# A change to a kernel

A Trainium2 kernel in Tile for eight cores. Each change is traced through the code before it is run; then its result is given, and at the end why.

## The inputs

From the reference program:

~~~python
D_MODEL = 1024
BATCH = 1
SEQ = 512
DEPTH = 2
CHUNK = 64
N_MIXERS = 2
N_CONV_LAYERS = (DEPTH + 1) // 2
N_SSD_LAYERS = DEPTH // 2
N_MOD = 6
EPS = 1e-6
SC_WIDTH = 3
M_EXPAND = 2
M_D_INNER = M_EXPAND * D_MODEL
M_HEAD_DIM = 64
M_N_HEADS = M_D_INNER // M_HEAD_DIM
M_N_GROUPS = 8
M_HEADS_PER_GROUP = M_N_HEADS // M_N_GROUPS
M_D_STATE = 128
M_CONV_WIDTH = 4
M_CONV_DIM = M_D_INNER + 2 * M_N_GROUPS * M_D_STATE
M_IN_DIM = M_D_INNER + M_CONV_DIM + M_N_HEADS
SSD_CHUNK = CHUNK
D_FF = -(-8 * D_MODEL // (3 * 256)) * 256
kernel_name = "hybrid_shortconv_ssd_streaming_trunk"
_drawn_inputs = setup_float32
def setup_float32(seed: int = 0) -> dict:
    key = jax.random.key(0)
    ks = jax.random.split(key, 20)
    f32 = jnp.float32
    nrm = lambda k, shape, scale: jax.random.normal(k, shape, f32) * scale
    dt_init = jnp.exp(jax.random.uniform(ks[11], (N_SSD_LAYERS, M_N_HEADS), f32,
                                         np.log(1e-3), np.log(1e-1)))
    return {
        "x": nrm(ks[0], (BATCH, SEQ, D_MODEL), 1.0),
        "c": nrm(ks[1], (BATCH, D_MODEL), 1.0),
        "ada_w": nrm(ks[2], (D_MODEL, DEPTH * N_MOD * D_MODEL), 0.5 * D_MODEL ** -0.5),
        "ada_b": nrm(ks[3], (DEPTH * N_MOD * D_MODEL,), 0.02),
        "norm_g": 1.0 + nrm(ks[4], (DEPTH, 4, D_MODEL), 0.02),
        "a_w_in": nrm(ks[5], (N_CONV_LAYERS, D_MODEL, 3 * D_MODEL), D_MODEL ** -0.5),
        "a_conv_w": nrm(ks[6], (N_CONV_LAYERS, SC_WIDTH, D_MODEL), SC_WIDTH ** -0.5),
        "a_w_out": nrm(ks[7], (N_CONV_LAYERS, D_MODEL, D_MODEL), D_MODEL ** -0.5),
        "m_w_in": nrm(ks[8], (N_SSD_LAYERS, D_MODEL, M_IN_DIM), D_MODEL ** -0.5),
        "m_conv_w": nrm(ks[9], (N_SSD_LAYERS, M_CONV_WIDTH, M_CONV_DIM), M_CONV_WIDTH ** -0.5),
        "m_conv_b": nrm(ks[10], (N_SSD_LAYERS, M_CONV_DIM), 0.02),
        "m_dt_bias": dt_init + jnp.log(-jnp.expm1(-dt_init)),
        "m_a_log": jnp.log(jax.random.uniform(ks[12], (N_SSD_LAYERS, M_N_HEADS), f32, 1.0, 16.0)),
        "m_d": 1.0 + nrm(ks[13], (N_SSD_LAYERS, M_N_HEADS), 0.1),
        "m_norm_g": 1.0 + nrm(ks[14], (N_SSD_LAYERS, M_D_INNER), 0.02),
        "m_w_out": nrm(ks[15], (N_SSD_LAYERS, M_D_INNER, D_MODEL), M_D_INNER ** -0.5),
        "f_w_in": nrm(ks[16], (DEPTH, D_MODEL, 2 * D_FF), D_MODEL ** -0.5),
        "f_w_out": nrm(ks[17], (DEPTH, D_FF, D_MODEL), D_FF ** -0.5),
    }
def setup_float32(seed=0):
    import zlib
    import numpy as np
    out = dict(_drawn_inputs(seed))
    spreads = {}
    factors = {'norm_g': 2.715, 'm_conv_b': 8.0, 'm_d': 28.264, 'm_norm_g': 42.831}
    for name, (base, spread) in spreads.items():
        noise = np.random.default_rng([zlib.crc32(name.encode()), seed]).standard_normal(out[name].shape)
        drawn = base * np.exp(spread * noise) if base else spread * noise
        out[name] = __import__('jax').numpy.asarray(drawn.astype(out[name].dtype))
    for name, factor in factors.items():
        out[name] = (out[name] * factor).astype(out[name].dtype)
    return out
def setup_inputs():
    return {k: jnp.asarray(v).astype(jnp.bfloat16) for k, v in setup_float32(0).items()}
~~~

## The kernel

This version passes the check below.

~~~python
from concourse import mybir, bass
F32 = mybir.dt.float32
BF = mybir.dt.bfloat16
I32 = mybir.dt.int32
ALU = mybir.AluOpType
ACTF = mybir.ActivationFunctionType
AX = mybir.AxisListType
G8 = [list(range(8))]
ET = mybir.EngineType
CORES = ("core_a", "core_b", "hbm")
P = 128
T = 512
NPC = 2
PT = T // NPC
ST = PT // 8
CH = 128
NCH = PT // CH
FF = 352
EPS = 1e-6
def input_shard_spec():
    return {
        "c": (None, CORES),
        "ada_w": (CORES, None),
        "a_conv_w": (None, None, CORES),
        "a_w_out": (None, CORES, None),
        "m_dt_bias": (None, CORES),
        "m_a_log": (None, CORES),
        "m_d": (None, CORES),
        "m_norm_g": (None, CORES),
        "m_w_out": (None, CORES, None),
        "f_w_out": (None, CORES, None),
    }
def kernel(tc, ins, outs):
    from contextlib import ExitStack
    nc = tc.nc
    out = outs[0]
    V, A, PE, PL, SP = nc.vector, nc.scalar, nc.tensor, nc.gpsimd, nc.sync
    with ExitStack() as es:
        es.enter_context(nc.allow_low_precision("bf16 matmul operands"))
        es.enter_context(nc.allow_non_contiguous_dma("small vectors"))
        const = es.enter_context(tc.tile_pool(name="const", bufs=1))
        wp = es.enter_context(tc.tile_pool(name="w", bufs=1))
        big = es.enter_context(tc.tile_pool(name="big", bufs=1))
        wk = es.enter_context(tc.tile_pool(name="wk", bufs=1))
        pmm = es.enter_context(tc.tile_pool(name="pmm", bufs=6, space=bass.MemoryType.PSUM))
        pch = es.enter_context(tc.tile_pool(name="pch", bufs=1, space=bass.MemoryType.PSUM))
        def mm_bank(dt=F32):
            n = 512 if dt == F32 else 1024
            return pmm.tile([P, n], dt, name="mm")
        cvec = const.tile([P, 1], BF, name="cvec")
        v1 = const.tile([96, P], BF, name="v1")
        v2 = const.tile([96, P], BF, name="v2")
        with tc.manual_schedule(engines={ET.Activation}):
            A.dma_start(out=cvec[:], in_=ins["c"][0, :].rearrange("(p o) -> p o", o=1))
            A.preload_act_table_set("natural_log_exp_and_others")
            A.dma_start(out=v1[:], in_=ins["ada_b"][:].rearrange("(j q) -> j q", q=P))
            A.dma_start(out=v2[0:64, :], in_=ins["norm_g"][:, :, :].rearrange("i n (f q) -> (i n f) q", q=P))
            A.dma_start(out=v2[64:67, :], in_=ins["a_conv_w"][0, :, :])
        pid = SP.partition_id()
        queue = []
        depth = [4]
        mixing = [False]
        def load(out, in_):
            i = SP.dma_start(out=out, in_=in_)
            if len(queue) >= depth[0]:
                tc.add_manual_dep(i.ins, queue[-depth[0]].ins.name,
                                  mybir.DependencyInfo(mybir.DependencyClass.Sync, mybir.DependencyReason.DATA),
                                  reason="short load queue")
            queue.append(i)
            if mixing[0]:
                issue_small()
        smalls = []
        def small(out, in_):
            smalls.append((out, in_))
        def issue_small():
            if smalls:
                o, i = smalls.pop(0)
                SP.dma_start(out=o, in_=i)
        for k in range(2):
            small(v2[67 + 4 * k:71 + 4 * k, :],
                         ins["m_conv_w"][0, :, bass.ds(pid * 256 + k * P, P)])
        for k in range(2):
            small(v2[75 + 4 * k:79 + 4 * k, :],
                         ins["m_conv_w"][0, :, bass.ds(pid * P + 2048 + 1024 * k, P)])
        small(v2[83:85, :], ins["m_norm_g"][0, :].rearrange("(j q) -> j q", q=P))
        cb0 = const.tile([1, 4, P], BF, name="cb0")
        small(cb0[0:1, 0:2, :],
                     ins["m_conv_b"][0:1, bass.ds(pid * 256, 256)].rearrange("o (j q) -> o j q", q=P))
        for k in range(2):
            small(cb0[0:1, 2 + k, :], ins["m_conv_b"][0:1, bass.ds(pid * P + 2048 + 1024 * k, P)])
        dtb = const.tile([P, 4], BF, name="dtb")
        small(dtb[:], ins["m_dt_bias"][0:1, :].to_broadcast([P, 4]))
        alog = const.tile([P, 4], BF, name="alog")
        small(alog[:], ins["m_a_log"][0:1, :].to_broadcast([P, 4]))
        dsk = const.tile([P, 2], BF, name="dsk")
        dv = ins["m_d"][0, :].rearrange("(b h) -> h b", h=2)
        for h in range(2):
            small(dsk[64 * h:64 * h + 64, :], dv[h:h + 1, :].to_broadcast([64, 2]))
        ada = wp.tile([P, 96, P], BF, name="ada", tag="sh1")
        adav = ins["ada_w"][:, :].rearrange("p (j q) -> p j q", q=P)
        def load_ada(lo, hi):
            for j in range(lo, hi, 8):
                load(ada[:, j:j + 8, :], adav[:, j:j + 8, :])
        xboth = wp.tile([P, 8, 1024], BF, name="xboth", tag="sh0")
        xin = xboth[:, 0:4, :]
        xn = xboth[:, 4:8, :]
        xv = ins["x"][0, :, :].rearrange("(k p) d -> p k d", p=P)
        load(xin[:, 0, :], xv[:, 0, :])
        load_ada(0, 8)
        load(xin[:, 1, :], xv[:, 1, :])
        load_ada(8, 16)
        load(xin[:, 2, :], xv[:, 2, :])
        load(xin[:, 3, :], xv[:, 3, :])
        wa = wp.tile([P, 8, 3, P], BF, name="wa")
        for b in (1, 2, 0):
            for kh in range(2):
                load(wa[:, 4 * kh:4 * kh + 4, b, :],
                             ins["a_w_in"][0, 512 * kh:512 * kh + 512, bass.ds(pid * P + b * 1024, P)].rearrange("(k p) q -> p k q", p=P))
        load_ada(16, 48)
        wao = wp.tile([P, 8, P], BF, name="wao")
        load(wao[:], ins["a_w_out"][0, :, :].rearrange("p (f q) -> p f q", q=P))
        xo = const.tile([ST * NPC, 1024], BF, name="xo")
        for q in range(NPC):
            load(xo[q * ST:(q + 1) * ST, :], ins["x"][0, bass.ds(pid * ST + q * PT, ST), :])
        load_ada(48, 96)
        wfi, wfo = [], []
        def load_ffn(i):
            w = wp.tile([P, 8, 2, FF], BF, name=f"wfi{i}")
            for kh in range(2):
                for b in range(2):
                    load(w[:, 4 * kh:4 * kh + 4, b, :],
                                 ins["f_w_in"][i, 512 * kh:512 * kh + 512, bass.ds(pid * FF + b * 2816, FF)].rearrange("(k p) q -> p k q", p=P))
            wo = wp.tile([P, 3, 1024], BF, name=f"wfo{i}")
            for k in range(2):
                load(wo[:, k, :], ins["f_w_out"][i, k * P:(k + 1) * P, :])
            load(wo[0:96, 2, :], ins["f_w_out"][i, 256:352, :])
            wfi.append(w)
            wfo.append(wo)
        mixing[0] = True
        load_ffn(0)
        depth[0] = 3
        wm = wp.tile([P, 8, 772], BF, name="wm")
        def wmcol(lo, n, off):
            for kh in range(2):
                load(wm[:, 4 * kh:4 * kh + 4, lo:lo + n],
                             ins["m_w_in"][0, 512 * kh:512 * kh + 512, bass.ds(off, n)].rearrange("(k p) q -> p k q", p=P))
        wmcol(512, 128, pid * 128 + 4096)
        wmcol(640, 128, pid * 128 + 5120)
        wmcol(768, 4, pid * 4 + 6144)
        wmcol(256, 256, pid * 256 + 2048)
        wmcol(0, 256, pid * 256)
        wmo = wp.tile([P, 2, 1024], BF, name="wmo")
        for k in range(2):
            load(wmo[:, k, :], ins["m_w_out"][0, k * P:(k + 1) * P, :])
        load_ffn(1)
        while smalls:
            issue_small()
        ident = const.tile([P, P], BF, name="ident")
        PL.memset(ident[:], 0.0)
        PL.affine_select(out=ident[:], in_=ident[:], compare_op=ALU.not_equal, fill=1.0, base=0,
                         pattern=[[-1, P]], channel_multiplier=1)
        ident8 = const.tile([P, P], BF, name="ident8")
        V.tensor_scalar(out=ident8[:], in0=ident[:], scalar1=0.125, scalar2=None, op0=ALU.mult)
        onesm = const.tile([P, P], BF, name="onesm")
        V.memset(onesm[:], 1.0 / 1024.0)
        onesf = const.tile([P, P], F32, name="onesf")
        V.memset(onesf[:], 1.0)
        onesr = const.tile([1, PT], BF, name="onesr")
        V.memset(onesr[:], 1.0)
        epsc = const.tile([P, 1], F32, name="epsc")
        V.memset(epsc[:], EPS)
        trif = const.tile([P, P], F32, name="trif")
        trib = const.tile([P, P], BF, name="trib")
        neg = const.tile([P, 4, P], BF, name="neg")
        def ssd_consts():
            PL.affine_select(out=trif[:], in_=onesf[:], compare_op=ALU.is_ge, fill=0.0, base=0,
                             pattern=[[1, P]], channel_multiplier=-1)
            PL.memset(neg[:], 0.0)
            for h in range(4):
                PL.affine_select(out=neg[:, h, :], in_=neg[:, h, :], compare_op=ALU.is_ge, fill=-1e30, base=0,
                                 pattern=[[1, P]], channel_multiplier=-1)
            V.tensor_copy(trib[:], trif[:])
        def rsqrt(dst, ms, tmp):
            A.activation(out=tmp, in_=ms, func=ACTF.Ln, bias=epsc[:])
            A.activation(out=dst, in_=tmp, func=ACTF.Exp, scale=-0.5)
        def sigmoid(t, src):
            A.activation(out=t, in_=src, func=ACTF.Exp, scale=-1.0)
            A.activation(out=t, in_=t, func=ACTF.Ln, bias=1.0)
            A.activation(out=t, in_=t, func=ACTF.Exp, scale=-1.0)
        csg = const.tile([P, 1], F32, name="csg")
        with tc.high_priority():
            sigmoid(csg[:], cvec[:])
        sc = const.tile([P, 1], BF, name="sc")
        PL.tensor_tensor(out=sc[:], in0=csg[:], in1=cvec[:], op=ALU.mult)
        vt = const.tile([P, 192], F32, name="vt")
        modt = const.tile([P, 96], F32, name="modt")
        allps = {}
        def mod_send(lo, hi):
            n = hi - lo
            pm = mm_bank()
            PE.matmul(pm[:, 0:n], lhsT=v1[:], rhs=ident8[0:96, lo:hi], start=True, stop=False)
            for j in range(lo, hi):
                PE.matmul(pm[:, j - lo:j - lo + 1], lhsT=ada[:, j, :], rhs=sc[:], start=False, stop=j == hi - 1)
            part = const.tile([P, n], F32, name=f"part{lo}")
            V.tensor_copy(part[:], pm[:, 0:n])
            allp = const.tile([P, 8, n], F32, name=f"allp{lo}")
            with tc.collective(replica_groups=G8, shared_outs=[allp[:]], sems=1, stream=f"m{lo}") as cc:
                inc = cc.remote_dma_broadcast_einops(allp[:], part[:], remote_sem=cc.sems[0], repeat="R p f -> S p R f")
                cc.wait_inc(cc.sems[0], inc, acquire=[allp[:]])
            allps[lo] = allp
        def mod_fin(lo, hi):
            allp = allps[lo]
            V.tensor_reduce(out=modt[:, lo:hi], in_=allp[:].rearrange("p r j -> p j r"), axis=AX.X, op=ALU.add)
        def mod_part(lo, hi):
            mod_send(lo, hi)
            mod_fin(lo, hi)
        def vec_transpose():
            pv = mm_bank(BF)
            PE.transpose(pv[:, 0:67], v2[0:67, :], ident[0:67, 0:67])
            V.tensor_copy(vt[:, 96:163], pv[:, 0:67])
        Sv = const.tile([P, 4, 8], F32, name="Sv")
        Gv = const.tile([P, 4, 8], F32, name="Gv")
        def modj(L, k):
            return modt[:, (L * 3 + k) * 8:(L * 3 + k + 1) * 8]
        def ng(L, post):
            o = 96 + ((L // 2) * 4 + (L % 2) * 2 + post) * 8
            return vt[:, o:o + 8]
        def mod_pre(L):
            V.scalar_tensor_tensor(out=Sv[:, L, :], in0=modj(L, 1), scalar=1.0, in1=ng(L, 0), op0=ALU.add, op1=ALU.mult)
        def mod_post(L):
            V.tensor_tensor(out=Gv[:, L, :], in0=modj(L, 2), in1=ng(L, 1), op=ALU.mult)
        hfull = [big.tile([P, 8, 8, ST], BF, name=f"h{q}") for q in range(NPC)]
        xr = [big.tile([P, 8, ST], F32, name=f"xr{q}") for q in range(NPC)]
        dga = const.tile([P, 3, P], BF, name="dga")
        ssq = const.tile([P, 4], F32, name="ssq")
        rst = const.tile([P, 4], F32, name="rst")
        rlt = const.tile([P, 4], F32, name="rlt")
        def xhat(k):
            V.tensor_scalar(out=xn[:, k, :], in0=xin[:, k, :], scalar1=rst[:, k:k + 1], scalar2=None, op0=ALU.mult)
        def flip(q):
            for fh in range(2):
                pt = mm_bank(BF)
                for i in range(4):
                    f = 4 * fh + i
                    for kk in range(2):
                        PE.transpose(pt[:, i * 256 + kk * P:i * 256 + (kk + 1) * P], xn[:, 2 * q + kk, f * P:(f + 1) * P], ident[:])
                pts[q, fh] = pt
        def first_h(q):
            for i in range(4):
                for fh in range(2):
                    f = 4 * fh + i
                    o = hin[q][fh][:, i, :]
                    s = pts[q, fh][:, i * 256:(i + 1) * 256]
                    if fh:
                        A.activation(out=o, in_=s, func=ACTF.Identity, scale=Sv[:, 0, f:f + 1], bias=modt[:, f:f + 1])
                    else:
                        V.tensor_scalar(out=o, in0=s, scalar1=Sv[:, 0, f:f + 1], scalar2=modt[:, f:f + 1],
                                        op0=ALU.mult, op1=ALU.add)
        def sqa(k):
            A.activation(out=xn[:, k, :], in_=xin[:, k, :], func=ACTF.Square, scale=1.0 / 32.0, accum_out=ssq[:, k:k + 1])
        pts = {}
        hin = [[wk.tile([P, 4, PT], BF, name=f"hi{q}{fh}", tag=f"hi{q}" if fh else f"sE{q}") for fh in range(2)] for q in range(NPC)]
        with tc.manual_schedule(engines={ET.Activation, ET.DVE, ET.PE}):
            sqa(0)
            V.scalar_tensor_tensor(out=xn[:, 1, :], in0=xin[:, 1, :], scalar=1.0 / 1024.0, in1=xin[:, 1, :],
                                   op0=ALU.mult, op1=ALU.mult, accum_out=ssq[:, 1:2])
            mod_send(0, 16)
            vec_transpose()
            rsqrt(rst[:, 0:2], ssq[:, 0:2], rlt[:, 0:2])
            sqa(2)
            sqa(3)
            xhat(0)
            xhat(1)
            flip(0)
            for k in range(3):
                V.tensor_scalar(out=dga[:, k, :], in0=ident[:], scalar1=vt[:, 160 + k:161 + k], scalar2=None, op0=ALU.mult)
            mod_fin(0, 16)
            mod_pre(0)
            first_h(0)
            rsqrt(rst[:, 2:4], ssq[:, 2:4], rlt[:, 2:4])
            xhat(2)
            xhat(3)
        def own_rows():
            pt = mm_bank(BF)
            for f in range(8):
                PE.transpose(pt[:, f * 64:(f + 1) * 64], xo[:, f * P:(f + 1) * P], ident[0:64, 0:64])
            for q in range(NPC):
                V.tensor_copy(xr[q][:], pt[:, 0:512].rearrange("p (f t) -> p f t", t=64)[:, :, q * ST:(q + 1) * ST])
        def y_partial(q, blocks):
            ys = wk.tile([P, 8, 8, ST], BF, name=f"ys{q}", tag=f"ys{q}")
            nb = len(blocks)
            pbs = {}
            passes = [range(nb)] if nb < 3 else [range(nb - 1), range(nb - 1, nb)]
            for ps in passes:
                for fp in range(4):
                    if fp not in pbs:
                        pbs[fp] = mm_bank()
                    for i in range(2):
                        f = fp * 2 + i
                        for n in ps:
                            w, rhs = blocks[n]
                            PE.matmul(pbs[fp][:, i * PT:(i + 1) * PT], lhsT=w(f), rhs=rhs,
                                      start=n == 0 and i == 0, stop=n == nb - 1 and i == 1)
                    if ps[-1] == nb - 1:
                        o = ys[:, :, 2 * fp:2 * fp + 2, :].rearrange("p r f t -> p f r t")
                        i_ = pbs[fp][:].rearrange("p (f r t) -> p f r t", f=2, t=ST)
                        if fp % 2:
                            V.tensor_copy(o, i_)
                        else:
                            A.copy(o, i_)
                    if not (fp == 3 and ps[-1] == nb - 1):
                        yield 0.27 * len(ps), 0.0
            return ys
        def a2a(q, ys):
            ya = wk.tile([P, 8, 8, ST], BF, name=f"ya{q}")
            with tc.collective(replica_groups=G8, shared_outs=[ya[:]], sems=1, stream=f"q{q}") as cc:
                inc = cc.remote_dma_broadcast_einops(
                    ya[:].rearrange("p r f t -> p r (f t)"), ys[:].rearrange("p r f t -> p r (f t)"),
                    remote_sem=cc.sems[0], rearrange="R p S e -> S p R e")
                cc.wait_inc(cc.sems[0], inc, acquire=[ya[:]])
            return ya
        def ag(q, hs):
            with tc.collective(replica_groups=G8, shared_outs=[hfull[q][:]], sems=1, stream=f"q{q}") as cc:
                inc = cc.remote_dma_broadcast_einops(
                    hfull[q][:].rearrange("p r f t -> p r (f t)"), hs[:].rearrange("p f t -> p (f t)"),
                    remote_sem=cc.sems[0], repeat="R p e -> S p R e")
                cc.wait_inc(cc.sems[0], inc, acquire=[hfull[q][:]])
        def bcf(ap):
            return ap.unsqueeze(2).to_broadcast([P, 8, ST])
        def bct(ap):
            return ap.unsqueeze(1).to_broadcast([P, 8, ST])
        def chain_body(L, q, ya):
            py = pch.tile([P, 512], F32, name=f"py{q}")
            pyv = py[:, 0:PT].rearrange("p (f t) -> p f t", t=ST)
            for s in range(8):
                PE.matmul(py[:, 0:PT], lhsT=ident[:], rhs=ya[:, s, :, :].rearrange("p f t -> p (f t)"),
                          start=s == 0, stop=s == 7)
            sq = wk.tile([P, 8, ST], BF, name=f"csq{q}")
            A.activation(out=sq[:], in_=pyv, func=ACTF.Square)
            gy = wk.tile([P, 8, ST], F32, name=f"cgy{q}")
            V.tensor_tensor(out=gy[:], in0=pyv, in1=bcf(Gv[:, L, :]), op=ALU.mult)
            yield 1.05, 0.7
            ms = py[:, PT:PT + ST]
            for f in range(8):
                PE.matmul(ms, lhsT=onesm[:], rhs=sq[:, f, :], start=f == 0, stop=f == 7)
            rl = wk.tile([P, ST], F32, name=f"crl{q}")
            rs = wk.tile([P, ST], F32, name=f"crs{q}")
            rsqrt(rs[:], ms, rl[:])
            t1 = wk.tile([P, 8, ST], F32, name=f"ct1{q}")
            V.tensor_tensor(out=t1[:], in0=gy[:], in1=bct(rs[:]), op=ALU.mult)
            if L == 3:
                xb = wk.tile([P, 8, ST], BF, name=f"cxb{q}")
                V.tensor_tensor(out=xb[:], in0=t1[:], in1=xr[q][:], op=ALU.add)
                yield 0.3, 1.8
                pt = mm_bank(BF)
                for f in range(8):
                    PE.transpose(pt[0:ST, f * P:(f + 1) * P], xb[:, f, :], ident[:])
                osd = wk.tile([ST, 1024], BF, name=f"os{q}")
                V.tensor_copy(osd[:, 0:512], pt[0:ST, 0:512])
                A.copy(osd[:, 512:1024], pt[0:ST, 512:1024])
                orc = wp.tile([ST, 8, 1024], BF, name=f"orc{q}", tag=f"sh{q}")
                with tc.collective(replica_groups=G8, shared_outs=[orc[:]], sems=1, stream=f"q{q}") as cc:
                    inc = cc.remote_dma_broadcast_einops(orc[:], osd[:], remote_sem=cc.sems[0], repeat="R p e -> S p R e")
                    cc.wait_inc(cc.sems[0], inc, acquire=[orc[:]])
                SP.dma_start(out=out[0, q * PT:(q + 1) * PT, :].rearrange("(r t) d -> t r d", t=ST), in_=orc[:])
                yield 0.9, 0.0
                return
            V.tensor_tensor(out=xr[q][:], in0=t1[:], in1=xr[q][:], op=ALU.add)
            sq2 = wk.tile([P, 8, ST], BF, name=f"csq{q}")
            A.activation(out=sq2[:], in_=xr[q][:], func=ACTF.Square)
            xs = wk.tile([P, 8, ST], F32, name=f"cgy{q}")
            V.tensor_tensor(out=xs[:], in0=xr[q][:], in1=bcf(Sv[:, L + 1, :]), op=ALU.mult)
            yield 0.3, 2.5
            ms2 = py[:, PT + ST:PT + 2 * ST]
            for f in range(8):
                PE.matmul(ms2, lhsT=onesm[:], rhs=sq2[:, f, :], start=f == 0, stop=f == 7)
            rl2 = wk.tile([P, ST], F32, name=f"crl{q}")
            rs2 = wk.tile([P, ST], F32, name=f"crs{q}")
            rsqrt(rs2[:], ms2, rl2[:])
            h1 = wk.tile([P, 8, ST], F32, name=f"ct1{q}")
            V.tensor_tensor(out=h1[:], in0=xs[:], in1=bct(rs2[:]), op=ALU.mult)
            hs = wk.tile([P, 8, ST], BF, name=f"hs{q}")
            V.tensor_tensor(out=hs[:], in0=h1[:], in1=bcf(modj(L + 1, 0)), op=ALU.add)
            ag(q, hs)
            yield 0.3, 4.5, 2 + L + q / 2
        def chain(L, q, ya):
            g = chain_body(L, q, ya)
            while True:
                with tc.high_priority():
                    try:
                        r = next(g)
                    except StopIteration:
                        return
                yield r
        def proj(dst, q, w):
            for k in range(8):
                PE.matmul(dst, lhsT=w(k), rhs=hfull[q][:, :, k, :], start=k == 0, stop=k == 7)
        def proj0(dst, q, w):
            order = (0, 4, 1, 5, 2, 6, 3, 7)
            for n, k in enumerate(order):
                PE.matmul(dst, lhsT=w(k), rhs=hin[q][k // 4][:, k % 4, :], start=n == 0, stop=n == 7)
        cv = big.tile([P, 2 + T], BF, name="cv")
        V.memset(cv[:, 0:2], 0.0)
        def conv_mixer(q):
            p1, p2 = mm_bank(), mm_bank()
            proj0(p1[:, 0:PT], q, lambda k: wa[:, k, 1, :])
            yield 1.05, 0.0
            csb = wk.tile([P, PT], BF, name=f"csb{q}")
            A.copy(csb[:], p1[:, 0:PT])
            proj0(p2[:, 0:PT], q, lambda k: wa[:, k, 2, :])
            V.tensor_tensor(out=cv[:, 2 + q * PT:2 + (q + 1) * PT], in0=p2[:, 0:PT], in1=csb[:], op=ALU.mult)
            yield 2.1, 0.0
            p3 = mm_bank()
            proj0(p3[:, 0:PT], q, lambda k: wa[:, k, 0, :])
            bsb = wk.tile([P, PT], BF, name=f"bsb{q}")
            A.copy(bsb[:], p3[:, 0:PT])
            yield 1.05, 0.0
            p4 = mm_bank()
            for k in range(3):
                PE.matmul(p4[:, 0:PT], lhsT=dga[:, k, :], rhs=cv[:, q * PT + k:q * PT + k + PT], start=k == 0, stop=k == 2)
            bu = wk.tile([P, PT], BF, name=f"bu{q}")
            V.tensor_tensor(out=bu[:], in0=p4[:, 0:PT], in1=bsb[:], op=ALU.mult)
            yield 0.4, 0.6
            return [(lambda f: wao[:, f, :], bu[:])]
        def ffn(i, q):
            gu = wk.tile([P, 3, PT], BF, name=f"gu{q}")
            for m in range(3):
                n = 128 if m < 2 else 96
                pb = mm_bank()
                proj(pb[0:n, 0:PT], q, lambda k: wfi[i][:, k, 0, m * P:m * P + n])
                yield 1.05, 0.0
                proj(pb[0:n, PT:2 * PT], q, lambda k: wfi[i][:, k, 1, m * P:m * P + n])
                th = wk.tile([P, PT], F32, name="fth", bufs=2)
                sigmoid(th[0:n, :], pb[0:n, 0:PT])
                sg = wk.tile([P, PT], F32, name="fsg", bufs=2)
                V.tensor_tensor(out=sg[0:n, :], in0=th[0:n, :], in1=pb[0:n, 0:PT], op=ALU.mult)
                V.tensor_tensor(out=gu[0:n, m, :], in0=sg[0:n, :], in1=pb[0:n, PT:2 * PT], op=ALU.mult)
                yield 1.05, 0.0 if m < 2 else 0.8
            blocks = []
            for m in range(3):
                n = 128 if m < 2 else 96
                blocks.append((lambda f, m=m, n=n: wfo[i][0:n, m, f * P:(f + 1) * P], gu[0:n, m, :]))
            return blocks
        vm = const.tile([P, 18], F32, name="vm")
        dgm = const.tile([P, 4, 4, P], BF, name="dgm")
        dgd = const.tile([P, 2, P], BF, name="dgd")
        na = const.tile([P, 4], F32, name="na")
        dskf = const.tile([P, 2], F32, name="dskf")
        pre = big.tile([P, 4, 4 + T], BF, name="pre")
        xbc = big.tile([P, 4, T], BF, name="xbc")
        state = big.tile([P, 4, 64], F32, name="state")
        stateb = big.tile([P, 4, 64], BF, name="stateb")
        def ssd_setup():
            pv = mm_bank(BF)
            PE.transpose(pv[:, 0:85], v2[0:85, :], ident[0:85, 0:85])
            V.tensor_copy(vm[:], pv[:, 67:85])
            for b in range(4):
                for k in range(4):
                    V.tensor_scalar(out=dgm[:, b, k, :], in0=ident[:], scalar1=vm[:, 4 * b + k:4 * b + k + 1],
                                    scalar2=None, op0=ALU.mult)
            V.tensor_copy(dskf[:], dsk[:])
            for b in range(2):
                V.tensor_scalar(out=dgd[:, b, :], in0=ident[:], scalar1=dskf[:, b:b + 1], scalar2=None, op0=ALU.mult)
            A.activation(out=na[:], in_=alog[:], func=ACTF.Exp)
            V.tensor_scalar(out=na[:], in0=na[:], scalar1=-1.0, scalar2=None, op0=ALU.mult)
            V.memset(pre[:, :, 0:3], 0.0)
        def ssd(q):
            t0 = q * PT
            n = 4 * NCH
            def wt(name, shape, dt=F32):
                return wk.tile(shape, dt, name=f"{name}{q}")
            hc = wk.tile([P, 8, PT], BF, name="hc", tag=f"ys{q}")
            for r in range(NCH):
                V.tensor_copy(hc[:, :, r * CH:(r + 1) * CH].rearrange("p f (r t) -> p f r t", t=ST),
                              hfull[q][:, 4 * r:4 * r + 4, :, :].rearrange("p r f t -> p f r t"))
            def pair(b2):
                pb = mm_bank()
                for i in range(2):
                    b = 2 * b2 + i
                    proj(pb[:, i * PT:(i + 1) * PT], q, lambda k: wm[:, k, 256 + b * P:256 + (b + 1) * P])
                for i in range(2):
                    o = pre[:, 2 * b2 + i, 3 + t0:3 + t0 + PT]
                    (A.copy if i else V.tensor_copy)(o, pb[:, i * PT:(i + 1) * PT])
            pair(1)
            yield 2.1, 0.0
            pd = mm_bank()
            for c in range(NCH):
                for k in range(8):
                    PE.matmul(pd[:, 4 * c:4 * c + 4], lhsT=hc[:, k, c * CH:(c + 1) * CH], rhs=wm[:, k, 768:772], start=k == 0, stop=k == 7)
            dx = wt("sdx", [P, NCH, 4])
            V.tensor_tensor(out=dx[:], in0=pd[:, 0:n].rearrange("p (c h) -> p c h", h=4),
                            in1=dtb[:].unsqueeze(1).to_broadcast([P, NCH, 4]), op=ALU.add)
            ab = wt("sab", [P, NCH, 4])
            V.scalar_tensor_tensor(out=ab[:], in0=dx[:], scalar=-1.0, in1=dx[:], op0=ALU.mult, op1=ALU.max)
            A.activation(out=ab[:], in_=ab[:], func=ACTF.Exp, scale=-1.0)
            A.activation(out=ab[:], in_=ab[:], func=ACTF.Ln, bias=1.0)
            dt = wt("sdt", [P, NCH, 4])
            V.scalar_tensor_tensor(out=dt[:], in0=dx[:], scalar=1e-30, in1=ab[:], op0=ALU.max, op1=ALU.add)
            ldt = wt("sldt", [P, n])
            A.activation(out=ldt[:], in_=dt[:].rearrange("p c h -> p (c h)"), func=ACTF.Ln)
            da = wt("sda", [P, NCH, 4])
            V.tensor_tensor(out=da[:], in0=dt[:], in1=na[:].unsqueeze(1).to_broadcast([P, NCH, 4]), op=ALU.mult)
            dah = wt("sdah", [P, NCH, 4], BF)
            V.tensor_copy(dah[:], da[:])
            dal = wt("sdal", [P, NCH, 4], BF)
            V.tensor_tensor(out=dal[:], in0=da[:], in1=dah[:], op=ALU.subtract)
            yield 0.5, 0.0
            pair(0)
            yield 2.1, 0.0
            pc = mm_bank()
            PE.matmul(pc[:, 0:n], lhsT=trif[:], rhs=da[:].rearrange("p c h -> p (c h)"), start=True, stop=True)
            PE.matmul(pc[:, n:2 * n], lhsT=onesf[:], rhs=da[:].rearrange("p c h -> p (c h)"), start=True, stop=True)
            ecd = wt("secd", [P, 2, NCH, 4])
            A.activation(out=ecd[:].rearrange("p a c h -> p (a c h)"), in_=pc[:, 0:2 * n], func=ACTF.Exp)
            bE = wt("sbE", [P, n])
            V.tensor_tensor(out=bE[:], in0=ldt[:], in1=pc[:, 0:n], op=ALU.subtract)
            dte = wt("sdte", [P, n])
            V.tensor_tensor(out=dte[:], in0=pc[:, n:2 * n], in1=bE[:], op=ALU.add)
            wst = wt("swst", [P, NCH, 4])
            A.activation(out=wst[:].rearrange("p c h -> p (c h)"), in_=dte[:], func=ACTF.Exp)
            def conv(b2):
                pb = mm_bank()
                for i in range(2):
                    b = 2 * b2 + i
                    for k in range(4):
                        PE.matmul(pb[:, i * PT:(i + 1) * PT], lhsT=dgm[:, b, k, :], rhs=pre[:, b, t0 + k:t0 + k + PT],
                                  start=k == 0, stop=False)
                    PE.matmul(pb[:, i * PT:(i + 1) * PT], lhsT=cb0[:, b, :], rhs=onesr[:], start=False, stop=True)
                th = wk.tile([P, 2 * PT], F32, name="sth", bufs=2)
                sigmoid(th[:], pb[:])
                V.tensor_tensor(out=xbc[:, 2 * b2:2 * b2 + 2, t0:t0 + PT],
                                in0=th[:].rearrange("p (b t) -> p b t", b=2),
                                in1=pb[:].rearrange("p (b t) -> p b t", b=2), op=ALU.mult)
            conv(1)
            yield 1.5, 0.0
            conv(0)
            yield 1.3, 0.0
            E = wk.tile([P, NCH, 4, P], BF, name=f"sE{q}", tag=f"sE{q}")
            for c in range(NCH):
                pcs = mm_bank()
                for h in range(4):
                    o = pcs[:, h * P:(h + 1) * P]
                    PE.matmul(o, lhsT=dah[:, c, h:h + 1].to_broadcast([P, P]), rhs=trib[:], start=h == 0, stop=False)
                    PE.matmul(o, lhsT=dal[:, c, h:h + 1].to_broadcast([P, P]), rhs=trib[:], start=False, stop=h == 3)
                PE.matmul(pcs[:], lhsT=ident[:], rhs=neg[:].rearrange("p h l -> p (h l)"), start=False, stop=True,
                          skip_group_check=True)
                for h in range(4):
                    A.activation(out=E[:, c, h, :], in_=pcs[:, h * P:(h + 1) * P], func=ACTF.Exp, bias=bE[:, 4 * c + h:4 * c + h + 1])
                yield 0.8, 0.0
            pz = mm_bank()
            for c in range(NCH):
                for k in range(8):
                    PE.matmul(pz[:, c * PT:(c + 1) * PT], lhsT=hc[:, k, c * CH:(c + 1) * CH], rhs=wm[:, k, 0:256],
                              start=k == 0, stop=k == 7)
            zth = wk.tile([P, 2 * PT], F32, name="sth", bufs=2)
            sigmoid(zth[:], pz[:])
            sz = wt("ssz", [P, NCH, PT], BF)
            V.tensor_tensor(out=sz[:].rearrange("p c e -> p (c e)"), in0=zth[:], in1=pz[:], op=ALU.mult)
            yield 2.1, 0.0
            xt, xw, bt, M = [], [], [], []
            for c in range(NCH):
                tc0 = t0 + c * CH
                Bm, Cm = xbc[:, 2, tc0:tc0 + CH], xbc[:, 3, tc0:tc0 + CH]
                pcb = mm_bank()
                PE.matmul(pcb[:, 0:P], lhsT=Bm, rhs=Cm, start=True, stop=True)
                cbs = wt(f"scb{c}", [P, P], BF)
                A.copy(cbs[:], pcb[:, 0:P])
                ptx = mm_bank(BF)
                for b in range(3):
                    PE.transpose(ptx[:, b * P:(b + 1) * P], xbc[:, b, tc0:tc0 + CH], ident[:])
                xb_ = wt(f"sxb{c}", [P, 3 * P], BF)
                A.copy(xb_[:], ptx[:, 0:384])
                xt.append(xb_[:, 0:256].rearrange("p (h e) -> p h e", h=4))
                bt.append(xb_[:, 256:384])
                m_ = wt(f"sM{c}", [P, 4, P], BF)
                V.tensor_tensor(out=m_[:], in0=E[:, c], in1=cbs[:].unsqueeze(1).to_broadcast([P, 4, P]), op=ALU.mult)
                M.append(m_)
                w_ = wt(f"sxw{c}", [P, 4, 64], BF)
                V.tensor_tensor(out=w_[:], in0=ptx[:, 0:256].rearrange("p (h e) -> p h e", h=4),
                                in1=wst[:, c, :].unsqueeze(2).to_broadcast([P, 4, 64]), op=ALU.mult)
                xw.append(w_)
                yield 0.4, 0.4
            ss = wt("sss", [P, NCH])
            yz = wt("syz", [P, NCH, 256], BF)
            for c in range(NCH):
                tc0 = t0 + c * CH
                first = q == 0 and c == 0
                last = q == NPC - 1 and c == NCH - 1
                Y = mm_bank()
                for b in range(2):
                    PE.matmul(Y[:, b * P:(b + 1) * P], lhsT=xbc[:, b, tc0:tc0 + CH], rhs=dgd[:, b, :], start=b == 0, stop=b == 1)
                for h in range(4):
                    PE.matmul(Y[:, h * 64:(h + 1) * 64], lhsT=M[c][:, h, :], rhs=xt[c][:, h, :], start=False,
                              stop=first and h == 3, skip_group_check=True)
                if not first:
                    PE.matmul(Y[:, 256:512], lhsT=xbc[:, 3, tc0:tc0 + CH], rhs=stateb[:].rearrange("p h e -> p (h e)"),
                              start=False, stop=True, skip_group_check=True)
                if not last:
                    pss = mm_bank()
                    PE.matmul(pss[:, 0:256], lhsT=bt[c], rhs=xw[c][:].rearrange("p h e -> p (h e)"), start=True, stop=True)
                    psv = pss[:, 0:256].rearrange("p (h e) -> p h e", h=4)
                    if first:
                        V.tensor_copy(state[:], psv)
                    else:
                        V.tensor_tensor(out=state[:], in0=state[:], in1=ecd[:, 1, c, :].unsqueeze(2).to_broadcast([P, 4, 64]), op=ALU.mult)
                        V.tensor_tensor(out=state[:], in0=state[:], in1=psv, op=ALU.add)
                    PL.tensor_copy(stateb[:], state[:])
                if first:
                    V.tensor_tensor(out=yz[:, c, :], in0=Y[:, 0:256], in1=sz[:, c, :], op=ALU.mult)
                else:
                    y1 = wk.tile([P, 256], F32, name="sy1")
                    y2 = wk.tile([P, 256], BF, name="sy2")
                    V.tensor_tensor(out=y1[:].rearrange("p (h e) -> p h e", h=4), in0=Y[:, 256:512].rearrange("p (h e) -> p h e", h=4),
                                    in1=ecd[:, 0, c, :].unsqueeze(2).to_broadcast([P, 4, 64]), op=ALU.mult)
                    V.tensor_tensor(out=y2[:], in0=y1[:], in1=Y[:, 0:256], op=ALU.add)
                    V.tensor_tensor(out=yz[:, c, :], in0=y2[:], in1=sz[:, c, :], op=ALU.mult)
                jk = wk.tile([P, 256], BF, name="sjk")
                A.activation(out=jk[:], in_=yz[:, c, :], func=ACTF.Square, scale=1.0 / 16.0, accum_out=ss[:, c:c + 1])
                yield 1.0, 1.0
            rl = wt("srl", [P, NCH])
            rg = wt("srg", [P, NCH])
            pn = mm_bank(BF)
            yt = wt("syt", [P, NCH, 256], BF)
            for c in range(NCH):
                rsqrt(rg[:, c:c + 1], ss[:, c:c + 1], rl[:, c:c + 1])
                V.tensor_scalar(out=yt[:, c, :], in0=yz[:, c, :], scalar1=rg[:, c:c + 1], scalar2=None, op0=ALU.mult)
                for b in range(2):
                    PE.transpose(pn[:, b * PT + c * CH:b * PT + (c + 1) * CH], yt[:, c, b * P:(b + 1) * P], ident[:])
            yn = wt("syn", [P, 2, PT], BF)
            A.activation(out=yn[:, 0, :], in_=pn[:, 0:PT], func=ACTF.Copy, scale=vm[:, 16:17])
            V.tensor_scalar(out=yn[:, 1, :], in0=pn[:, PT:2 * PT], scalar1=vm[:, 17:18], scalar2=None, op0=ALU.mult)
            yield 0.4, 0.6
            return [(lambda f, b=b: wmo[:, b, f * P:(f + 1) * P], yn[:, b, :]) for b in range(2)]
        DEPTH4 = 4
        done = set()
        def stream(q):
            for L in range(DEPTH4):
                while q and (L, q - 1) not in done:
                    yield None
                blocks = yield from (conv_mixer(q) if L == 0 else ssd(q) if L == 2 else ffn(L // 2, q))
                done.add((L, q))
                ys = yield from y_partial(q, blocks)
                ya = a2a(q, ys)
                yield (0.54 if L == 2 else 0.27), 3.5, 0.1 + L / 10
                while ("mod", L) not in done:
                    yield None
                yield from chain(L, q, ya)
        def extras():
            own_rows()
            yield 0.5, 0.0
            mod_send(16, 48)
            yield 0.9, 3.5
            mod_fin(16, 48)
            mod_post(0), mod_pre(1), mod_post(1)
            done.update([("mod", 0), ("mod", 1)])
            yield 0.0, 14.0
            mod_send(48, 96)
            yield 1.3, 5.0
            mod_fin(48, 96)
            mod_pre(2), mod_post(2), mod_pre(3), mod_post(3)
            done.update([("mod", 2), ("mod", 3)])
            yield 0.0, 8.0
            ssd_consts()
            ssd_setup()
            yield 0.2, 0.0
        def second_h():
            flip(1)
            first_h(1)
            yield 1.0, 0.0
        live = [[9.0, 1, stream(0)], [14.5, 1.5, stream(1)], [14.0, 0, extras()], [11.0, 0, second_h()]]
        now = 9.0
        with tc.manual_schedule(engines={ET.PE, ET.Pool, ET.DVE, ET.Activation}):
            while live:
                blocked = set()
                while True:
                    c = [s for s in live if id(s) not in blocked]
                    assert c, "trunk order"
                    first = min(max(s[0], now) for s in c)
                    s = min((s for s in c if max(s[0], now) <= first + 0.3), key=lambda s: s[1])
                    try:
                        r = next(s[2])
                    except StopIteration:
                        live.remove(s)
                        break
                    if r is None:
                        blocked.add(id(s))
                        continue
                    now = max(now, s[0]) + r[0]
                    s[0] = now + r[1]
                    if len(r) > 2:
                        s[1] = r[2]
                    break
~~~

## The check

Each version is built for the chip and then run in the instruction-level simulator with its race detector on. The run must end, and the outputs must be finite and agree with the reference within bounds. A version can fail by a data race, a semaphore race, a deadlock, NaN or inf, wrong values, a read of memory that it has not written, or a refusal by the build. The simulator fills memory that was never written with NaN and refuses most reads of bytes that still belong to an earlier tile. Tile gives a tile its slot at its first write; tiles of one tag take their slots in the order in which the code first writes them, while other ready work may be reordered; a deadlock over slots is found when the kernel is built.

## Change 1, to the kernel above

~~~diff
--- before.py
+++ after.py
@@ -122,7 +122,6 @@
         xo = const.tile([ST * NPC, 1024], BF, name="xo")
         for q in range(NPC):
             load(xo[q * ST:(q + 1) * ST, :], ins["x"][0, bass.ds(pid * ST + q * PT, ST), :])
-        load_ada(48, 96)
         wfi, wfo = [], []
         def load_ffn(i):
             w = wp.tile([P, 8, 2, FF], BF, name=f"wfi{i}")
@@ -136,9 +135,10 @@
             load(wo[0:96, 2, :], ins["f_w_out"][i, 256:352, :])
             wfi.append(w)
             wfo.append(wo)
+        load_ffn(0)
         mixing[0] = True
-        load_ffn(0)
-        depth[0] = 3
+        depth[0] = 2
+        load_ada(48, 96)
         wm = wp.tile([P, 8, 772], BF, name="wm")
         def wmcol(lo, n, off):
             for kh in range(2):
@@ -149,6 +149,7 @@
         wmcol(768, 4, pid * 4 + 6144)
         wmcol(256, 256, pid * 256 + 2048)
         wmcol(0, 256, pid * 256)
+        depth[0] = 1
         wmo = wp.tile([P, 2, 1024], BF, name="wmo")
         for k in range(2):
             load(wmo[:, k, :], ins["m_w_out"][0, k * P:(k + 1) * P, :])
@@ -454,10 +455,12 @@
             pv = mm_bank(BF)
             PE.transpose(pv[:, 0:85], v2[0:85, :], ident[0:85, 0:85])
             V.tensor_copy(vm[:], pv[:, 67:85])
+            yield 0.1, 1.5
             for b in range(4):
                 for k in range(4):
                     V.tensor_scalar(out=dgm[:, b, k, :], in0=ident[:], scalar1=vm[:, 4 * b + k:4 * b + k + 1],
                                     scalar2=None, op0=ALU.mult)
+                yield 0.0, 1.5
             V.tensor_copy(dskf[:], dsk[:])
             for b in range(2):
                 V.tensor_scalar(out=dgd[:, b, :], in0=ident[:], scalar1=dskf[:, b:b + 1], scalar2=None, op0=ALU.mult)
@@ -646,28 +649,27 @@
                     yield None
                 yield from chain(L, q, ya)
         def extras():
+            mod_send(16, 48)
+            yield 0.9, 0.0
             own_rows()
-            yield 0.5, 0.0
-            mod_send(16, 48)
-            yield 0.9, 3.5
+            yield 0.5, 3.5
             mod_fin(16, 48)
             mod_post(0), mod_pre(1), mod_post(1)
             done.update([("mod", 0), ("mod", 1)])
-            yield 0.0, 14.0
+            yield 0.0, 13.0
+            ssd_consts()
+            yield from ssd_setup()
             mod_send(48, 96)
-            yield 1.3, 5.0
+            yield 1.3, 6.0
             mod_fin(48, 96)
             mod_pre(2), mod_post(2), mod_pre(3), mod_post(3)
             done.update([("mod", 2), ("mod", 3)])
-            yield 0.0, 8.0
-            ssd_consts()
-            ssd_setup()
-            yield 0.2, 0.0
+            yield 0.0, 0.0
         def second_h():
             flip(1)
             first_h(1)
             yield 1.0, 0.0
-        live = [[9.0, 1, stream(0)], [14.5, 1.5, stream(1)], [14.0, 0, extras()], [11.0, 0, second_h()]]
+        live = [[9.0, 1, stream(0)], [14.5, 1.5, stream(1)], [14.0, 1.2, extras()], [11.0, 0, second_h()]]
         now = 9.0
         with tc.manual_schedule(engines={ET.PE, ET.Pool, ET.DVE, ET.Activation}):
             while live:
~~~

### Trace

1. Hunks in order.
   - Hunk 1 removes `load_ada(48, 96)` after `xo`.
   - Hunk 2 issues `load_ffn(0)` before `mixing[0] = True`, sets `depth[0] = 2`, then loads `ada` 48..95.
   - Hunk 3 sets `depth[0] = 1` before `wmo`.
   - Hunk 4 makes `ssd_setup` a generator with five yields. It writes one `mm` bank, `vm`, `dgm`, `dskf`, `dgd`, `na` and `pre`.
   - Hunk 5 reorders `extras`: `mod_send(16, 48)` comes first, then `own_rows`, then the SSD constants and setup, and only then `mod_send(48, 96)`. The tiles include `modt`, `Sv`, `Gv`, `vm`, `dgm`, `trib` and `neg`.
   - Hunk 6 gives `extras` priority 1.2 instead of 0.

2. Do the loads still cover their readers? `load` appends after indexing, so depth 2 waits on the second-last load and depth 1 on the last. Both are earlier on SP, so no cycle forms. Twelve smalls are queued. After `mixing` is set there are 6 `ada` loads and 10 `wm` loads, so all twelve go out by the sixth `wm` load. Every load is traced before `ssd_setup` or `mod_send` reads its bytes, and `wp` tiles other than `sh0`/`sh1` have their own slots. `orc{q}` reuses `sh{q}` only at the very end. The load hunks close as timing only.

3. Is the generator legal? `yield from ssd_setup()` in `extras` is the only call, and each yield has two numbers, which `r[0]` and `r[1]` accept. No tile shape, operand or allocation is new, so there is no space question.

4. Are PSUM slots at risk under the new interleaving? The added yields in `ssd_setup` come after `V.tensor_copy(vm[:], pv[:, 67:85])` has been traced, so its bank is not held across them. `pm` is likewise copied out within the `mod_send` step. A three-block `y_partial` holds 4 of 6 banks. Whether others join it depends on the schedule, which step 6 runs by hand.

5. What do the chains need from `extras`? `stream` guards with `while ("mod", L) not in done`. But `chain_body` at layer L also reads the next layer: `in1=bcf(Sv[:, L + 1, :])` in its second step and `modj(L + 1, 0)` in its third. At L = 0 this needs `Sv[:, 1]`, and `mod_pre(1)` runs before `("mod", 0)` is added, so it closes. At L = 1 it needs `Sv[:, 2]` and `modt` columns 48..55. Those are written by `mod_pre(2)` and `mod_fin(48, 96)`, which come after `("mod", 1)`. The guard does not cover them, so only the schedule numbers do.

6. Run the selection loop. S0 and S1 are the streams, X is `extras`, H is `second_h`; each time is `now` after the step, and a ready time is the entry's `s[0]`.
   - S0 conv: 10.05, 12.15. H: 13.15, then ends. S0: 14.2, then 14.6 with ready time 15.2.
   - X (1.2 against S1's 1.5) runs `mod_send(16, 48)`: 15.5. S0 runs `y_partial`: 15.77, 16.04, 16.31. Then `a2a`: now 16.58, S0 ready 20.08, priority 0.1.
   - X `own_rows`: 17.08, ready 20.58. S1 conv: 18.13, 20.23. S0 is blocked on mod 0; S1: 21.28.
   - X `mod_fin(16, 48)` at 21.28, ready 34.28. Mods 0 and 1 are done.
   - S0 chain 0: 22.33, ready 23.03. S1: 22.73. S0: 23.33, ready 25.83. S1 `y_partial` and `a2a`: 24.41, ready 27.91. S0 third step: 26.13, ready 30.63, priority 2.
   - S1 chain 0: 28.96, then 29.96, ready 32.46. S0 `ffn`: 31.68, 32.73. S1 third step: 33.03, ready 37.53, priority 2.5. S0: 34.08.

7. Continue from X's return.
   - X is within 0.3, so it runs `ssd_consts` and the first part of setup at 34.28: now 34.38, ready 35.88.
   - S0: 35.43, 36.48. X b=0 at 36.48, ready 37.98. S0: 37.53, ready 38.33. S1 is blocked on `(1, 0)`.
   - X b=1 at 37.98, ready 39.48. S0 `y_partial`, first pass: 38.87, 39.41. X b=2 at 39.48, ready 40.98. S0: 40.02, 40.56, then second pass 40.83. X b=3 at 40.98, ready 42.48. S0: 41.25, 41.52. Then `a2a`: 41.79, ready 45.29, priority 0.2.
   - S1 `ffn`: 42.84. X finishes setup and runs `mod_send(48, 96)`: now 44.14, ready 44.14 + 6.0 = 50.14.
   - S1: 45.19. S0, with mod 1 done, starts chain 1: now 46.34, ready 47.04. S1: 47.39.
   - S0 has the lowest priority number and runs the second step of chain 1 at 47.39.

   No bank was taken by X or S1 during S0's four-bank `y_partial`, so the slot question of step 4 closes for this stretch.

8. What does that step read? With L = 1 it emits `V.tensor_tensor(out=xs[:], in0=xr[q][:], in1=bcf(Sv[:, 2, :]), ...)`. So far only `mod_pre(0)` and `mod_pre(1)` have written `Sv`, that is rows 0 and 1. `mod_pre(2)` is emitted only when X resumes at 50.14 or later. DVE is inside `manual_schedule`, so both instructions keep that order on one strict FIFO engine, which is what the Trainium skill's TensorE page states for DVE queues. Tile derives dependencies from traced accesses: the later write gets ordered after the read, not the reverse. Row 2 of `Sv` is therefore never written when it is read.

9. Could the margin hide an arithmetic slip? From 34.28, X needs at least 0.1 + 1.5 + 4 × 1.5 + 1.3 + 6.0 = 14.9, so 49.18 at the earliest. S0 is ready at 47.04, and one S1 step of 1.05 cannot carry it past that. The gap is about two units, and the order is fixed by Python, not by chip timing. The old order, with setup after the second `mod_fin`, emitted `mod_pre(2)` near 40.

10. Weighing: the load, PSUM and generator changes close. The certain fault is the read of `Sv[:, 2, :]` before its only writer. The bytes belong to a `const` tile with its own slot and hold the simulator's NaN fill. The values would spread to `xs`, `h1` and the gathered `hs`, but the unwritten read comes first and NaN is its consequence. The forecast is a failure by a read of never-written memory, with NaN as the nearest alternative label.

Verdict before the run: it reads memory that it has not written, or goes out of bounds (chance of passing: 4 in 100).

### Result

The version read memory that it had not written, or went out of bounds.

~~~text
concourse.bass_interp.WorkerFailure: Worker process crashed during simulation: 1 (exit code 1), 2 (exit code 1), 3 (exit code 1), 4 (exit code 1), 5 (exit code 1), 6 (exit code 1), 7 (exit code 1), 8 (exit code 1)
Worker 1 raised RuntimeError: Attempt to read data for sbuf tensor Sv_229 (id: 37) accessed memory that's uninitialized
(The other workers' errors are in this exception's `raised`, and on stderr.)
~~~

## Trying a fix

Steps 5 and 8 found it: the message's `Sv_229` is the `Sv` tile, read as `Sv[:, 2, :]` at L = 1 before `mod_pre(2)`. A repair can guard each chain by the next layer's vectors too, whatever the schedule numbers; changing `stream` keeps the new order of `extras`.

~~~diff
--- before.py
+++ after.py
@@ -646,5 +646,5 @@
                 ya = a2a(q, ys)
                 yield (0.54 if L == 2 else 0.27), 3.5, 0.1 + L / 10
-                while ("mod", L) not in done:
+                while ("mod", min(L + 1, DEPTH4 - 1)) not in done:
                     yield None
                 yield from chain(L, q, ya)
~~~

Chain 1 now starts only after `extras` adds `("mod", 2)`, which follows `mod_pre(2)` and also all of `ssd_setup`, so the SSD tiles are covered as well. `extras` waits on no stream, so the selection loop always finds a runnable entry. By hand it resumes at 50.14, then stream 0 starts its chain. Stream 1 holds four `mm` banks while that chain uses only `pch`. The main risk is a hidden slot or race fault in the changed interleaving. Chance of passing: 90 in 100.

The patched version passed the check.

The run confirms that chain 1 with the wider guard reads only written rows, and that no slot or race fault appeared in this interleaving; the patched version was not run on a chip. The patch cures the fault and keeps the change's order. The same guard also places `ssd_setup` before stream 0's `ssd`. It also holds back the first step of chain 1, which reads only `Gv[:, 1, :]` and no vector of the next layer. At L = 0, 2 and 3 it adds nothing: marks 0 and 1 are set together, marks 2 and 3 are set together, and at L = 3 the mark is the old one.

## Why change 1 failed

Tile derives dependencies from the accesses in the order in which they are traced, so no dependency can place a later-traced write before an earlier-traced read. This rule comes from the language and fits the run. The passing kernel has the same weak guard; only its yield numbers protected it, since they resumed `extras` for `mod_pre(2)` before stream 0 was ready for chain 1. A chip would be harmed: DVE would multiply by whatever those bytes held.

The trace in hindsight. The deciding steps were 5, which found that the guard covers L while the chain reads L + 1, and 7 to 8, which ran the schedule to the read at 47.39 with the writer at 50.14. Recounting reproduces those times, the bound 14.9 giving 49.18, and the twelve smalls. One slip: step 1 lists "Hunk 6", but change 1 prints five hunks, the priority edit lying in the fifth. It does not change the verdict. The result settles that an unwritten `Sv` is met before any NaN report; the row is inferred, not named, though the pass with only the guard changed bears it out. No step rested on left-out lines, and no second fault showed.

To carry over. When work is reordered among hand-scheduled Python generators, list every index a guarded step reads, including L + 1, and check that the guard itself waits for its writer; yield times that happened to work protect nothing once the numbers change.
